# Winograd-style operand sums for paired contraction tiles: scratch placement, slot reuse and trip timing in the input projection

A Trainium2 kernel in Tile, reviewed for correctness before it was run.

## The reference

~~~python
import jax, jax.numpy as jnp
from jax import lax
import numpy as np
D_MODEL = 4096
BATCH = 1
SEQ = 256
DEPTH = 1
MIX_WIDTH = D_MODEL
CONV_WIDTH = MIX_WIDTH // 2
ATTN_WIDTH = MIX_WIDTH - CONV_WIDTH
HEAD_DIM = 128
N_Q_HEADS = ATTN_WIDTH // HEAD_DIM
N_KV_HEADS = max(1, N_Q_HEADS // 4)
GQA_GROUP = N_Q_HEADS // N_KV_HEADS
KV_WIDTH = N_KV_HEADS * HEAD_DIM
WINDOW = 128
BLOCK = 128
DN_ALPHA = (2.0 * DEPTH) ** 0.25
DN_BETA = (8.0 * DEPTH) ** -0.25
LN_EPS = 1e-5
NEG_INF = -1e30
OFF_CB = 0
OFF_CC = OFF_CB + CONV_WIDTH
OFF_CH = OFF_CC + CONV_WIDTH
OFF_CZ = OFF_CH + CONV_WIDTH
OFF_Q = OFF_CZ + CONV_WIDTH
OFF_K = OFF_Q + ATTN_WIDTH
OFF_V = OFF_K + KV_WIDTH
OFF_AZ = OFF_V + KV_WIDTH
PROJ_WIDTH = OFF_AZ + ATTN_WIDTH
kernel_name = "hybrid_shortconv_swa_deepnorm_encoder"
def layer_norm(x, g, b):
    xf = x.astype(jnp.float32)
    mu = jnp.mean(xf, axis=-1, keepdims=True)
    var = jnp.mean(jnp.square(xf - mu), axis=-1, keepdims=True)
    y = (xf - mu) * lax.rsqrt(var + LN_EPS) * g.astype(jnp.float32) + b.astype(jnp.float32)
    return y.astype(x.dtype)
def alibi_slopes(n_heads):
    h = jnp.arange(1, n_heads + 1, dtype=jnp.float32)
    return jnp.exp2(-8.0 * h / n_heads)
def centred_short_conv(u, w):
    up = jnp.pad(u, ((0, 0), (1, 1), (0, 0)))
    return up[:, :-2] * w[0] + up[:, 1:-1] * w[1] + up[:, 2:] * w[2]
def banded_window_attention(q, k, v, sink):
    b, s, _ = q.shape
    nb = s // BLOCK
    qb = q.reshape(b, nb, BLOCK, N_KV_HEADS, GQA_GROUP, HEAD_DIM).astype(jnp.float32)
    def band(t):
        t = t.reshape(b, nb, BLOCK, N_KV_HEADS, HEAD_DIM).astype(jnp.float32)
        tp = jnp.pad(t, ((0, 0), (1, 1), (0, 0), (0, 0), (0, 0)))
        return jnp.concatenate([tp[:, :-2], tp[:, 1:-1], tp[:, 2:]], axis=2)
    kb, vb = band(k), band(v)
    scores = jnp.einsum("bnqhgd,bnkhd->bnhgqk", qb, kb) * (HEAD_DIM ** -0.5)
    blk = jnp.arange(nb, dtype=jnp.int32)[:, None]
    q_pos = blk * BLOCK + jnp.arange(BLOCK, dtype=jnp.int32)[None, :]
    k_pos = (blk - 1) * BLOCK + jnp.arange(3 * BLOCK, dtype=jnp.int32)[None, :]
    dist = jnp.abs(q_pos[:, :, None] - k_pos[:, None, :])
    valid = (dist <= WINDOW) & (k_pos[:, None, :] >= 0) & (k_pos[:, None, :] < s)
    slopes = alibi_slopes(N_Q_HEADS).reshape(N_KV_HEADS, GQA_GROUP)
    bias = -slopes[None, None, :, :, None, None] * dist[None, :, None, None].astype(jnp.float32)
    scores = jnp.where(valid[None, :, None, None], scores + bias, NEG_INF)
    sink_l = sink.astype(jnp.float32).reshape(1, 1, N_KV_HEADS, GQA_GROUP, 1, 1)
    m = jnp.maximum(jnp.max(scores, axis=-1, keepdims=True), sink_l)
    p = jnp.exp(scores - m)
    denom = jnp.sum(p, axis=-1, keepdims=True) + jnp.exp(sink_l - m)
    out = jnp.einsum("bnhgqk,bnkhd->bnqhgd", p / denom, vb)
    return out.reshape(b, s, ATTN_WIDTH).astype(q.dtype)
def hybrid_layer(x, w_in, conv_w, sink, w_out, ln_g, ln_b):
    p = x @ w_in
    c_b = p[..., OFF_CB:OFF_CC]
    c_c = p[..., OFF_CC:OFF_CH]
    c_h = p[..., OFF_CH:OFF_CZ]
    c_z = p[..., OFF_CZ:OFF_Q]
    a_q = p[..., OFF_Q:OFF_K]
    a_k = p[..., OFF_K:OFF_V]
    a_v = p[..., OFF_V:OFF_AZ]
    a_z = p[..., OFF_AZ:PROJ_WIDTH]
    y_conv = c_b * centred_short_conv(c_c * c_h, conv_w) * jax.nn.silu(c_z)
    y_attn = banded_window_attention(a_q, a_k, a_v, sink) * jax.nn.silu(a_z)
    y = jnp.concatenate([y_conv, y_attn], axis=-1) @ w_out
    return layer_norm(DN_ALPHA * x + y, ln_g, ln_b)
def setup_inputs(seed: int = 0) -> dict:
    key = jax.random.key(seed)
    ks = jax.random.split(key, 10)
    x = jax.random.normal(ks[0], (BATCH, SEQ, D_MODEL), jnp.float32)
    emb_ln_g = 1.0 + 0.02 * jax.random.normal(ks[1], (D_MODEL,), jnp.float32)
    emb_ln_b = 0.02 * jax.random.normal(ks[2], (D_MODEL,), jnp.float32)
    col_scale = (jnp.ones((PROJ_WIDTH,), jnp.float32)
                 .at[OFF_CH:OFF_CZ].set(DN_BETA)
                 .at[OFF_V:OFF_AZ].set(DN_BETA))
    w_in = (jax.random.normal(ks[3], (DEPTH, D_MODEL, PROJ_WIDTH), jnp.float32)
            * (D_MODEL ** -0.5) * col_scale)
    conv_w = jax.random.normal(ks[4], (DEPTH, 3, CONV_WIDTH), jnp.float32) * (3.0 ** -0.5)
    sink = 0.5 * jax.random.normal(ks[5], (DEPTH, N_Q_HEADS), jnp.float32)
    w_out = (jax.random.normal(ks[6], (DEPTH, MIX_WIDTH, D_MODEL), jnp.float32)
             * (MIX_WIDTH ** -0.5) * DN_BETA)
    ln_g = 1.0 + 0.02 * jax.random.normal(ks[7], (DEPTH, D_MODEL), jnp.float32)
    ln_b = 0.02 * jax.random.normal(ks[8], (DEPTH, D_MODEL), jnp.float32)
    return {"x": x, "emb_ln_g": emb_ln_g, "emb_ln_b": emb_ln_b, "w_in": w_in,
            "conv_w": conv_w, "sink": sink, "w_out": w_out, "ln_g": ln_g, "ln_b": ln_b}
def reference(x, emb_ln_g, emb_ln_b, w_in, conv_w, sink, w_out, ln_g, ln_b):
    h = layer_norm(x, emb_ln_g, emb_ln_b)
    for l in range(DEPTH):
        h = hybrid_layer(h, w_in[l], conv_w[l], sink[l], w_out[l], ln_g[l], ln_b[l])
    return h
_drawn_inputs = setup_inputs
def setup_inputs(seed=0):
    import zlib
    import numpy as np
    out = dict(_drawn_inputs(seed))
    spreads = {}
    factors = {'emb_ln_g': 2.707, 'emb_ln_b': 2.752, 'sink': 64.0, 'ln_g': 7.968, 'ln_b': 7.991}
    for name, (base, spread) in spreads.items():
        noise = np.random.default_rng([zlib.crc32(name.encode()), seed]).standard_normal(out[name].shape)
        drawn = base * np.exp(spread * noise) if base else spread * noise
        out[name] = __import__('jax').numpy.asarray(drawn.astype(out[name].dtype))
    for name, factor in factors.items():
        out[name] = (out[name] * factor).astype(out[name].dtype)
    return out
~~~

## The kernel before

This version deadlocked:

~~~text
DeadlockException: Deadlock detected!
Tile xs_695 (needed by I-696, InstTensorTensor from kernel.py::461) is waiting for a slot of tag 'wraw4' of pool 'psc' (bufs=1); all of that tag's slots are held by wraw4_665.
Tile wraw_740 (needed by I-741, InstDMACopy from kernel.py::102) is waiting for a slot of tag 'wraw' (without tag= or offset=, a tile's tag is its name) of pool 'wpool' (bufs=3); all of that tag's slots are held by wraw_605, wraw_635, wraw_710.
If the tiles on a line above must be live at the same time, raise bufs= for their tag or give some of them another tag.
  line 789, in kernel: with _tile.TileContext(nc) as tc:
~~~

~~~python
import math
from contextlib import ExitStack
import concourse.bass as bass
import concourse.tile as tile
from concourse import mybir
from concourse._compat import with_exitstack
F32 = mybir.dt.float32
F32R = mybir.dt.float32r
AF = mybir.ActivationFunctionType
ALU = mybir.AluOpType
AX = mybir.AxisListType
P = 128
D = 4096
S = 256
KT = D // P
HEADS = 16
GROUP = 4
CONV_T = 16
WINDOW = 128
LN_EPS = 1e-5
ALPHA = 2.0 ** 0.25
NEG = -1e32
HK = KT // 2
PIECE = HK * P
CHUNKS = [512] * 7 + [256] * 2
Y_ORDER = list(range(16, 32)) + list(range(16))
C_CB, C_CC, C_CH, C_CZ, C_Q, C_K, C_V, C_AZ = 0, 4, 8, 12, 16, 20, 21, 22
NG = HEADS // GROUP
W = 512
PK = PIECE // W
NPC = KT // PK
IN_ORDER = [C_K, C_V]
for _g in range(NG):
    IN_ORDER += [C_AZ + _g, C_Q + _g]
for _c in range(NG):
    IN_ORDER += [C_CC + _c, C_CH + _c, C_CZ + _c, C_CB + _c]
HW = W // 2
HT = S // 2
PAIRS = [0, 0] + [4] * 11 + [6] * (len(IN_ORDER) - 14) + [0]
N_SC = 4
ORDERS = {0: "s" * 8, 4: "sSsSssSsSs", 6: "sSsSSsSsSSs"}
def units(ci):
    q, p, us = 2 * PAIRS[ci] // PK, 0, []
    for u in ORDERS[PAIRS[ci]]:
        if u == "s":
            us.append(("in", ci, q))
            q += 1
        else:
            us.append(("pair", ci, p))
            p += 1
    assert q == NPC and p == PAIRS[ci]
    return us
IN_STEPS = [u for ci in range(len(IN_ORDER)) for u in units(ci)]
IN_PIECES = [u[1:] for u in IN_STEPS if u[0] == "in"]
IN_PAIRS = [u[1:] for u in IN_STEPS if u[0] == "pair"]
N_IN = len(IN_STEPS)
@with_exitstack
def encoder_kernel(ctx: ExitStack, tc: tile.TileContext, x, emb_g, emb_b, wi, ws, conv_w, sink, wo, ln_g, ln_b, out):
    nc = tc.nc
    PSUM = bass.MemoryType.PSUM
    const = ctx.enter_context(tc.tile_pool(name="const", bufs=1))
    wpool = ctx.enter_context(tc.tile_pool(name="wpool", bufs=3))
    small = ctx.enter_context(tc.tile_pool(name="small", bufs=4))
    ps_acc = ctx.enter_context(tc.tile_pool(name="ps_acc", bufs=4, space=PSUM))
    pps = ExitStack()
    ps_att = pps.enter_context(tc.tile_pool(name="ps_att", bufs=4, space=PSUM))
    ps_p = None
    dram = ctx.enter_context(tc.tile_pool(name="dram", bufs=1, space=bass.MemoryType.DRAM))
    yd = [dram.tile([P, GROUP, S], F32, name=f"yd{q}") for q in range(NPC - 1)]
    ctx.enter_context(tc.manual_schedule())
    steps = list(IN_STEPS)
    chunks = []
    c0 = 0
    for w in CHUNKS:
        pk = PIECE // w
        chunks.append((c0, w, pk, len(steps)))
        for q in range(KT // pk):
            steps.append(("out", c0 * KT // PIECE, q))
        c0 += w
    raw, wh, wl = {}, {}, {}
    psc = pc = None
    n_raw = 0
    def raw_tile(kind):
        nonlocal n_raw
        if kind == "pair" and pc is not None:
            return pc.tile([P, PIECE], F32, name="praw", bufs=3)
        if psc is None or kind == "out":
            return wpool.tile([P, PIECE], F32, name="wraw")
        n_raw += 1
        if n_raw % 4 == 0:
            return psc.tile([P, PIECE], F32, name="wraw4")
        return wpool.tile([P, PIECE], F32, name="wraw")
    def load(j, to=None):
        if j >= len(steps):
            return
        kind, a, b = steps[j]
        if to is None:
            to = raw[j] = raw_tile(kind)
        if kind == "pair":
            nc.sync.dma_start(out=to[:, 0:4 * HW], in_=ws[IN_PAIRS.index((a, b))])
        else:
            nc.sync.dma_start(out=to, in_=wi[IN_PIECES.index((a, b))] if kind == "in" else wo[a + b])
    def sums(j):
        if j >= len(steps) or steps[j][0] != "pair":
            return
        r = raw[j].rearrange("p (b w) -> p b w", w=HW)
        nc.vector.tensor_tensor(r[:, 4:6, :], r[:, 1:3, :], r[:, 0:1, :].to_broadcast([P, 2, HW]), op=ALU.add)
        nc.vector.tensor_tensor(r[:, 6, :], r[:, 5, :], r[:, 1, :], op=ALU.add)
        nc.vector.tensor_tensor(r[:, 7, :], r[:, 6, :], r[:, 3, :], op=ALU.add)
    def part(j, t):
        return t[:, HW:] if steps[j][0] == "pair" else t
    def split_hi(j):
        over = j == len(steps) - 1
        wh[j] = wpool.tile([P, PIECE], F32R, name="whi", tag="wraw" if over else "whi")
        nc.scalar.activation(part(j, wh[j]), part(j, raw[j]), AF.Copy)
    def split_lo(j):
        over = j == len(steps) - 1
        wl[j] = wpool.tile([P, PIECE], F32R, name="wlo", tag="wraw" if over else "wlo")
        nc.vector.tensor_tensor(part(j, wl[j]), part(j, raw.pop(j)), part(j, wh[j]).bitcast(F32), op=ALU.subtract)
    def split(j):
        if j < len(steps):
            split_hi(j)
            split_lo(j)
    ident = const.tile([P, P], F32, name="ident")
    nc.gpsimd.memset(ident, 1.0)
    nc.gpsimd.affine_select(ident, ident, pattern=[[1, P]], base=0, channel_multiplier=-1,
                            compare_op=ALU.is_equal, fill=0.0)
    g_c = const.tile([P, KT], F32, name="g_c")
    b_c = const.tile([P, KT], F32, name="b_c")
    cw = const.tile([P, CONV_T, 3], F32, name="cw")
    sk = const.tile([P, HEADS], F32, name="sk")
    xT = const.tile([P, KT, 2 * S], F32R, name="xT")
    musd = const.tile([P, 2, 4], F32, name="musd")
    eps_t = const.tile([P, 1], F32, name="eps_t")
    nc.vector.memset(eps_t, LN_EPS)
    acc = {}
    def mm(j):
        _, ci, q = steps[j]
        hi, lo = wh.pop(j), wl.pop(j)
        first = j == 0 or steps[j - 1][1] != ci
        last = j == N_IN - 1 or steps[j + 1][1] != ci
        for k in range(PK):
            kt = q * PK + k
            for i in range(2):
                if first and k == 0:
                    acc[ci, i] = ps_acc.tile([P, W], F32, name="acc")
                a = acc[ci, i]
                xh, xl = xT[:, kt, i * P:(i + 1) * P], xT[:, kt, S + i * P:S + (i + 1) * P]
                hk, lk = hi[:, k * W:(k + 1) * W], lo[:, k * W:(k + 1) * W]
                nc.tensor.matmul(a, xh, hk, start=(first and k == 0), stop=False)
                nc.tensor.matmul(a, xh, lk, start=False, stop=False)
                nc.tensor.matmul(a, xl, hk, start=False, stop=(last and k == PK - 1))
    pacc, SC = {}, []
    def mm_pair(j):
        _, ci, p = steps[j]
        hi, lo = (t.pop(j).rearrange("p (b w) -> p b w", w=HW) for t in (wh, wl))
        last = p == PAIRS[ci] - 1
        if p == 0:
            for k in range(2):
                pacc[ci, k] = ps_p.tile([P, 2, HW], F32, name="pacc")
        a, b = 2 * p, 2 * p + 1
        x = lambda kt, i: (xT[:, kt, i * HT:(i + 1) * HT], xT[:, kt, (2 + i) * HT:(3 + i) * HT])
        S, k = SC[p // N_SC], p % N_SC
        sc = lambda n: (S[:, k, 0, n, :], S[:, k, 1, n, :])
        p0, p1, c0, c1 = pacc[ci, 0], pacc[ci, 1], acc[ci, 0], acc[ci, 1]
        for (ah, al), w, o, opens, closes in (
                (x(a, 0), 2, p0[:, 0, :], True, False), (x(b, 0), 3, c0[:, 0:HW], False, False),
                (sc(2), 1, c0[:, HW:W], False, False), (x(b, 1), 7, c1[:, 0:HW], False, False),
                (sc(0), 5, p1[:, 1, :], True, False), (x(a, 1), 6, p0[:, 1, :], False, True),
                (sc(1), 4, p1[:, 0, :], False, True)):
            nc.tensor.matmul(o, ah, hi[:, w, :], start=(opens and p == 0), stop=False)
            nc.tensor.matmul(o, ah, lo[:, w, :], start=False, stop=False)
            nc.tensor.matmul(o, al, hi[:, w, :], start=False, stop=(closes and last))
    def small_chain(dst, w):
        sd = small.tile([P, w], F32, name="sd")
        nc.scalar.activation(sd, dst[:, :, 1], AF.Sqrt, bias=eps_t)
        v = small.tile([P, w], F32, name="v")
        nc.vector.tensor_scalar(v, dst[:, :, 1], LN_EPS, -0.5, op0=ALU.add, op1=ALU.mult)
        y0 = small.tile([P, w], F32, name="y0")
        nc.vector.reciprocal(y0, sd)
        t = small.tile([P, w], F32, name="t")
        nc.vector.tensor_tensor(t, y0, y0, op=ALU.mult)
        nc.vector.tensor_tensor(t, t, v, op=ALU.mult)
        nc.vector.scalar_tensor_tensor(dst[:, :, 2], t, 1.5, y0, op0=ALU.add, op1=ALU.mult)
        nc.vector.scalar_tensor_tensor(dst[:, :, 3], dst[:, :, 0], -1.0, dst[:, :, 2], op0=ALU.mult, op1=ALU.mult)
    with tc.tile_pool(name="pro", bufs=1) as pro:
        warm = small.tile([P, 1], F32, name="sd")
        nc.scalar.activation(warm, eps_t, AF.Sqrt)
        xs = [pro.tile([P, D], F32, name=f"x{i}") for i in range(2)]
        hT = pro.tile([P, KT, S], F32, name="hT")
        def x_load(i):
            for c0, c1 in ((0, 1024), (1024, 2048), (2048, 3072), (3072, 3584), (3584, 4096)):
                nc.sync.dma_start(out=xs[i][:, c0:c1], in_=x[i * P:(i + 1) * P, c0:c1])
        first = [wpool.tile([P, PIECE], F32, name=f"first{j}", tag="whi") for j in range(2)]
        x_load(0)
        nc.sync.dma_start(out=g_c, in_=emb_g)
        nc.sync.dma_start(out=b_c, in_=emb_b)
        load(0, first[0])
        load(1, first[1])
        x_load(1)
        for j in range(2, 4):
            load(j)
        nc.sync.dma_start(out=cw, in_=conv_w)
        nc.sync.dma_start(out=sk, in_=bass.AP(tensor=sink.tensor, offset=sink.offset, ap=[[0, P], [1, HEADS]]))
        load(4)
        NQ = KT // 4
        st = [pro.tile([P, NQ, 6], F32, name=f"st{i}") for i in range(2)]
        def stats(i, c):
            nc.vector.bn_stats(st[i][:, c, :], xs[i][:, c * 512:(c + 1) * 512])
        def stats_end(i):
            nc.vector.bn_aggr(musd[:, i, 0:2], st[i])
            small_chain(musd[:, i:i + 1, :], 1)
        def norm(i, q):
            sl = slice(q * 512, (q + 1) * 512)
            nc.vector.tensor_scalar(xs[i][:, sl], xs[i][:, sl], musd[:, i, 0:1], musd[:, i, 2:3],
                                    op0=ALU.subtract, op1=ALU.mult)
        def transp(i, q, pool, name):
            pt = pool.tile([P, 4, P], F32, name=name)
            for k in range(4):
                kt = q * 4 + k
                nc.tensor.transpose(pt[:, k, :], xs[i][:, kt * P:(kt + 1) * P], ident)
            return pt
        def turned1(i, q, pt):
            for k in range(4):
                kt = q * 4 + k
                nc.scalar.activation(hT[:, kt, i * P:(i + 1) * P], pt[:, k, :], AF.Identity, scale=g_c[:, kt:kt + 1],
                                     bias=b_c[:, kt:kt + 1])
        pair = {}
        def transp2(q, tiles=(0, 1)):
            for half in range(2):
                if tiles[0] == 0:
                    pair[q, half] = ps_att.tile([P, 2, S], F32, name="att")
                for k in range(2):
                    kt = q * 4 + half * 2 + k
                    for i in tiles:
                        nc.tensor.transpose(pair[q, half][:, k, i * P:(i + 1) * P], xs[i][:, kt * P:(kt + 1) * P],
                                            ident)
        def turned2(q):
            for half in range(2):
                pt = pair.pop((q, half))
                for k in range(2):
                    kt = q * 4 + half * 2 + k
                    nc.scalar.activation(hT[:, kt, :], pt[:, k, :], AF.Identity, scale=g_c[:, kt:kt + 1],
                                         bias=b_c[:, kt:kt + 1])
        for i in range(2):
            acc[0, i] = ps_acc.tile([P, W], F32, name="acc")
        def first_mm(q, i):
            for k in range(PK):
                kt = q * PK + k
                nc.tensor.matmul(acc[0, i], hT[:, kt, i * P:(i + 1) * P], first[q][:, k * W:(k + 1) * W],
                                 start=(kt == 0), stop=False)
        def x_split(q):
            sl = slice(q * 4, q * 4 + 4)
            nc.vector.tensor_copy(xT[:, sl, 0:S], hT[:, sl, :])
            nc.vector.tensor_tensor(xT[:, sl, S:2 * S], hT[:, sl, :], xT[:, sl, 0:S].bitcast(F32), op=ALU.subtract)
        for c in range(NQ):
            stats(0, c)
        stats_end(0)
        wu = ps_att.tile([P, 512], F32, name="att")
        for _ in range(2):
            nc.tensor.matmul(wu, ident, xs[0][:, 3072:3584], start=True, stop=True)
        t0 = []
        for q in range(2):
            norm(0, q)
            t0.append(transp(0, q, ps_att, "att"))
        for q in range(2):
            turned1(0, q, t0[q])
            first_mm(q, 0)
        for q in range(2, NQ):
            norm(0, q)
        for c in range(NQ):
            stats(1, c)
        transp2(2, (0,))
        transp2(3, (0,))
        stats_end(1)
        split_hi(2)
        for q in range(NQ):
            norm(1, q)
        t1 = [transp(1, q, ps_acc, "acc") for q in range(2)]
        transp2(2, (1,))
        turned1(1, 0, t1[0])
        first_mm(0, 1)
        transp2(3, (1,))
        turned1(1, 1, t1[1])
        first_mm(1, 1)
        turned2(2)
        split_lo(2)
        load(5)
        x_split(2)
        turned2(3)
        x_split(3)
        split(3)
        load(6)
        transp2(4)
        mm(2)
        turned2(4)
        x_split(4)
        split(4)
        load(7)
        transp2(5)
        mm(3)
        turned2(5)
        x_split(5)
        split(5)
        load(8)
        transp2(6)
        mm(4)
        turned2(6)
        x_split(6)
        split(6)
        load(9)
        transp2(7)
        mm(5)
        turned2(7)
        x_split(7)
        split(7)
        load(10)
        mm(6)
        split(8)
        load(11)
        x_split(0)
        split(9)
        load(12)
        x_split(1)
    n_pro = 7
    tab = const.tile([P, 2, S], F32, name="tab")
    ph, phs = ExitStack(), ExitStack()
    psc = phs.enter_context(tc.tile_pool(name="psc", bufs=1))
    SC.append(psc.tile([P, N_SC, 2, 3, HT], F32R, name="SC0"))
    e_tile = lambda: psc.tile([P, 2, 2, HW], F32, name="e")
    pa = ph.enter_context(tc.tile_pool(name="pa", bufs=1))
    pps.close()
    ps_att = pps.enter_context(tc.tile_pool(name="ps_att2", bufs=2, space=PSUM))
    ps_p = pps.enter_context(tc.tile_pool(name="ps_p", bufs=2, space=PSUM))
    def build_tab():
        ti = pa.tile([P, 2, S], F32, name="ti", tag="s")
        nc.gpsimd.iota(ti, pattern=[[-P, 2], [1, S]], base=0, channel_multiplier=-1,
                       allow_small_or_imprecise_dtypes=True)
        tf = pa.tile([P, 2, S], F32, name="tf", tag="p", bufs=2)
        nc.vector.tensor_scalar(tf, ti, -1.0, None, op0=ALU.mult)
        nc.vector.tensor_tensor(tf, tf, ti, op=ALU.max)
        nc.vector.tensor_scalar(ti, tf, float(WINDOW), NEG, op0=ALU.is_gt, op1=ALU.mult)
        nc.vector.tensor_tensor(tab, ti, tf, op=ALU.subtract)
    def token_tile(pool, name, ci, func, scale=1.0):
        t = pool.tile([P, 2, W], F32, name=name, tag="tm")
        for i in range(2):
            nc.scalar.activation(t[:, i, :], acc.pop((ci, i)), func, scale=scale)
        return t
    def turned(t):
        return [turned_bank(t, b) for b in range(2)]
    def turned_bank(t, b):
        ps = ps_att.tile([P, 2, S], F32, name="att")
        for c in range(2):
            for i in range(2):
                nc.tensor.transpose(ps[:, c, i * P:(i + 1) * P], t[:, i, (2 * b + c) * P:(2 * b + c + 1) * P], ident)
        return ps
    def halves(hi, lo, src):
        nc.scalar.activation(hi, src, AF.Copy)
        nc.vector.tensor_tensor(lo, src, hi.bitcast(F32), op=ALU.subtract)
    st_ = {}
    kT = pa.tile([P, NG, 2, S], F32R, name="kT")
    v = pa.tile([P, 2, 2, W], F32R, name="v")
    def end_k(ci, g):
        st_["k"] = token_tile(pa, "k", ci, AF.Copy)
    def k_turn(g):
        for b, ps in enumerate(turned(st_.pop("k"))):
            halves(kT[:, 2 * b:2 * b + 2, 0, :], kT[:, 2 * b:2 * b + 2, 1, :], ps)
    def end_v(ci, g):
        for i in range(2):
            halves(v[:, i, 0, :], v[:, i, 1, :], acc.pop((ci, i)))
    def end_z(ci, g):
        st_["z"] = whole_tile(pa, "z", ci, AF.Silu)
    def z_tr(b):
        if b == 0:
            st_["zT"] = pa.tile([P, GROUP, S], F32, name="zT")
        nc.scalar.activation(st_["zT"][:, 2 * b:2 * b + 2, :], turned_bank(st_["z"], b), AF.Copy)
    def end_q(ci, g):
        st_["q"] = whole_tile(pa, "q", ci, AF.Copy, P ** -0.5)
    def q_tr(b):
        ps = st_["qps"] = turned_bank(st_["q"], b)
        q = st_["qhl"] = pa.tile([P, 2, 2, S], F32R, name="qhl")
        nc.scalar.activation(q[:, 0, :, :], ps, AF.Copy)
    def q_lo(b):
        q = st_["qhl"]
        nc.vector.tensor_tensor(q[:, 1, :, :], st_.pop("qps"), q[:, 0, :, :].bitcast(F32), op=ALU.subtract)
    def scores(h):
        g, a = h // GROUP, h % 2
        q = st_["qhl"]
        s_ps = st_["s", h] = ps_att.tile([P, 2, S], F32, name="att")
        for b in range(2):
            o = s_ps[:, b, :]
            qh, ql = q[:, 0, a, b * P:(b + 1) * P], q[:, 1, a, b * P:(b + 1) * P]
            nc.tensor.matmul(o, qh, kT[:, g, 0, :], start=True, stop=False)
            nc.tensor.matmul(o, qh, kT[:, g, 1, :], start=False, stop=False)
            nc.tensor.matmul(o, ql, kT[:, g, 0, :], start=False, stop=True)
    def exps(h):
        slope = 2.0 ** (-8.0 * (h + 1) / HEADS)
        s = pa.tile([P, 2, S], F32, name="s")
        nc.vector.scalar_tensor_tensor(s, tab, slope, st_.pop(("s", h)), op0=ALU.mult, op1=ALU.add)
        m = small.tile([P, 2], F32, name="m")
        nc.vector.tensor_reduce(m, s, axis=AX.X, op=ALU.max)
        nm = small.tile([P, 2], F32, name="nm")
        nc.vector.tensor_scalar(nm, m, sk[:, h:h + 1], -1.0, op0=ALU.max, op1=ALU.mult)
        p = pa.tile([P, 2, S], F32, name="p", bufs=2)
        den = small.tile([P, 2], F32, name="den")
        es = small.tile([P, 2], F32, name="es")
        for b in range(2):
            nc.scalar.activation(p[:, b, :], s[:, b, :], AF.Exp, bias=nm[:, b:b + 1], accum_out=den[:, b:b + 1])
        nc.scalar.activation(es, nm, AF.Exp, bias=sk[:, h:h + 1])
        st_["p", h] = p, den, es
    def norms(h):
        p, den, es = st_["p", h]
        nc.vector.tensor_tensor(den, den, es, op=ALU.add)
        rd = small.tile([P, 2], F32, name="rd")
        nc.vector.reciprocal(rd, den)
        for b in range(2):
            nc.scalar.activation(p[:, b, :], p[:, b, :], AF.Identity, scale=rd[:, b:b + 1])
    def p_tr(h):
        p = st_.pop(("p", h))[0]
        t_ps = ps_att.tile([P, 2, S], F32, name="att")
        for kb in range(2):
            for b in range(2):
                nc.tensor.transpose(t_ps[:, kb, b * P:(b + 1) * P], p[:, b, kb * P:(kb + 1) * P], ident)
        t = pa.tile([P, 2, 2, S], F32R, name="pT")
        nc.scalar.activation(t[:, 0, :, :], t_ps, AF.Copy)
        st_["pT", h] = t, t_ps
    def p_lo(h):
        t, t_ps = st_["pT", h]
        nc.vector.tensor_tensor(t[:, 1, :, :], t_ps, t[:, 0, :, :].bitcast(F32), op=ALU.subtract)
    def pv(h):
        t, g = st_.pop(("pT", h))[0], h // GROUP
        o_ps = st_["o", h] = ps_att.tile([P, S], F32, name="att")
        for kb in range(2):
            vh, vl = v[:, kb, 0, g * P:(g + 1) * P], v[:, kb, 1, g * P:(g + 1) * P]
            nc.tensor.matmul(o_ps, vh, t[:, 0, kb, :], start=(kb == 0), stop=False)
            nc.tensor.matmul(o_ps, vh, t[:, 1, kb, :], start=False, stop=False)
            nc.tensor.matmul(o_ps, vl, t[:, 0, kb, :], start=False, stop=(kb == 1))
    def out_z(h):
        if h % GROUP == 0:
            st_["ya"] = pa.tile([P, GROUP, S], F32, name="ya")
        nc.vector.tensor_tensor(st_["ya"][:, h % GROUP, :], st_.pop(("o", h)), st_["zT"][:, h % GROUP, :], op=ALU.mult)
        if h % GROUP == GROUP - 1:
            nc.sync.dma_start(out=yd[h // GROUP], in_=st_["ya"])
    HEAD_STEPS = [(1, q_tr, 0), (2, q_lo, 0), (3, scores, 0), (4, scores, 1), (4, exps, 0), (5, q_tr, 1), (5, exps, 1),
                  (5, norms, 0), (6, p_tr, 0), (6, q_lo, 1), (6, norms, 1), (7, scores, 2), (7, p_lo, 0)]
    SPREAD = [(8, pv, 0), (8, exps, 2), (9, p_tr, 1), (9, out_z, 0), (9, norms, 2), (10, scores, 3), (10, p_lo, 1),
              (11, pv, 1), (11, exps, 3), (12, p_tr, 2), (12, out_z, 1), (12, norms, 3), (13, p_lo, 2), (14, pv, 2),
              (14, p_tr, 3), (15, out_z, 2), (15, p_lo, 3), (16, pv, 3), (17, out_z, 3)]
    DENSE = [(8, pv, 0), (8, p_tr, 1), (8, exps, 2), (9, scores, 3), (9, out_z, 0), (9, p_lo, 1), (9, norms, 2),
             (10, pv, 1), (10, p_tr, 2), (10, exps, 3), (11, out_z, 1), (11, p_lo, 2), (11, norms, 3), (12, pv, 2),
             (12, p_tr, 3), (13, out_z, 2), (13, p_lo, 3), (14, pv, 3), (15, out_z, 3)]
    def open_pc():
        nonlocal pc
        ph.close()
        pc = ph.enter_context(tc.tile_pool(name="pc", bufs=1))
        SC.append(pc.tile([P, 6 - N_SC, 2, 3, HT], F32R, name="SC1"))
    def x_sums(p0, n, t):
        xf = t[:, 0:2 * n * S].rearrange("p (r k t) -> p r k t", r=n, k=2)
        for r in range(n):
            kt = 2 * (p0 + r)
            nc.vector.tensor_tensor(xf[:, r, :, :], xT[:, kt:kt + 2, 0:S].bitcast(F32),
                                    xT[:, kt:kt + 2, S:2 * S].bitcast(F32), op=ALU.add)
        a11, a12, a21, a22 = (xf[:, :, k, i * HT:(i + 1) * HT] for i in range(2) for k in range(2))
        s = t[:, 2 * n * S:4 * n * S].rearrange("p (r k t) -> p r k t", r=n, k=4)
        for k, o0, o1, op in ((0, a21, a22, ALU.subtract), (3, s[:, :, 0, :], a11, ALU.subtract),
                              (1, a11, a21, ALU.subtract), (2, a12, s[:, :, 3, :], ALU.add)):
            nc.vector.tensor_tensor(s[:, :, k, :], o0, o1, op=op)
        for r in range(n):
            c, k = SC[(p0 + r) // N_SC], (p0 + r) % N_SC
            halves(c[:, k, 0, :, :], c[:, k, 1, :, :], s[:, r, 0:3, :])
            x = xT[:, 2 * (p0 + r), :]
            halves(x[:, HT:2 * HT], x[:, 3 * HT:4 * HT], s[:, r, 3, :])
    def pair_sums(ci):
        e = st_["e", ci] = e_tile()
        p0, p1 = (pacc.pop((ci, k)) for k in range(2))
        nc.scalar.activation(e[:, 0, 0, :], p0[:, 0, :], AF.Copy)
        u = e[:, 1, 0, :]
        nc.vector.tensor_tensor(u, e[:, 0, 0, :], p0[:, 1, :], op=ALU.add)
        nc.vector.tensor_tensor(e[:, 0, 1, :], p1[:, 1, :], u, op=ALU.subtract)
        nc.vector.tensor_tensor(u, u, p1[:, 0, :], op=ALU.add)
        nc.vector.tensor_tensor(e[:, 1, 1, :], p1[:, 1, :], e[:, 1, 0, :], op=ALU.subtract)
    def whole(t, ci):
        e = st_.pop(("e", ci))
        for i in range(2):
            nc.vector.tensor_tensor(t[:, i, :], acc.pop((ci, i)), e[:, i, :, :].rearrange("p b w -> p (b w)"),
                                    op=ALU.add)
    def whole_tile(pool, name, ci, func, scale=1.0):
        if ("e", ci) not in st_:
            return token_tile(pool, name, ci, func, scale)
        t = pool.tile([P, 2, W], F32, name=name, tag="tm")
        whole(t, ci)
        if func is not AF.Copy or scale != 1.0:
            nc.scalar.activation(t, t, func, scale=scale)
        return t
    def factor(name, ci):
        u = pc.tile([P, 2, W], F32, name=name, tag="ug")
        if ("e", ci) in st_:
            whole(u, ci)
        else:
            for i in range(2):
                nc.scalar.activation(u[:, i, :], acc.pop((ci, i)), AF.Copy)
        return u
    def product(key, other):
        u = st_[key]
        nc.vector.tensor_tensor(u, u, st_[other], op=ALU.mult)
    def end_cc(ci, c):
        st_["c"] = whole_tile(pc, "cc", ci, AF.Copy)
    def end_ch(ci, c):
        st_["u"] = factor("u", ci)
    def conv_tr(c, b):
        if b == 0:
            st_["t"] = [pc.tile([P, 2, S], F32, name=f"t{k}") for k in range(2)]
        ps = st_["ps", b] = turned_bank(st_["u"], b)
        for a in range(2):
            k = 4 * c + 2 * b + a
            nc.scalar.activation(st_["t"][b][:, a, :], ps[:, a, :], AF.Identity, scale=cw[:, k, 1:2])
    def conv_mul(c, b):
        ps = st_.pop(("ps", b))
        for a in range(2):
            k, d, u = 4 * c + 2 * b + a, st_["t"][b][:, a, :], ps[:, a, :]
            nc.vector.scalar_tensor_tensor(d[:, 1:S], u[:, 0:S - 1], cw[:, k, 0:1], d[:, 1:S],
                                           op0=ALU.mult, op1=ALU.add)
            nc.vector.scalar_tensor_tensor(d[:, 0:S - 1], u[:, 1:S], cw[:, k, 2:3], d[:, 0:S - 1],
                                           op0=ALU.mult, op1=ALU.add)
    def end_cz(ci, c):
        st_["s"] = whole_tile(pc, "sz", ci, AF.Silu)
    def end_cb(ci, c):
        st_["g"] = factor("g", ci)
    def gate_tr(c, b):
        st_["ps", b] = turned_bank(st_["g"], b)
    def gate_mul(c, b):
        y = st_["t"][b]
        nc.vector.tensor_tensor(y, st_.pop(("ps", b)), y, op=ALU.mult)
        if c < NG - 1:
            nc.sync.dma_start(out=yd[NG + c][:, 2 * b:2 * b + 2, :], in_=y)
    def y_load(q):
        t = st_["y", q] = pc.tile([P, GROUP, S], F32, name="yl", tag="praw", bufs=3)
        nc.sync.dma_start(out=t, in_=yd[q])
    def y_split(q):
        d = xT[:, 4 * q:4 * q + 4, :]
        if q < NPC - 1:
            halves(d[:, :, 0:S], d[:, :, S:2 * S], st_.pop(("y", q)))
        else:
            for b in range(2):
                halves(d[:, 2 * b:2 * b + 2, 0:S], d[:, 2 * b:2 * b + 2, S:2 * S], st_["t"][b])
    build_tab()
    later = {}
    def at(j, fn, *a):
        later.setdefault(j, []).append((fn, a))
    ENDS = [(C_AZ, end_z), (C_V, end_v), (C_K, end_k), (C_Q, end_q), (C_CZ, end_cz), (C_CH, end_ch), (C_CC, end_cc),
            (C_CB, end_cb)]
    def chunk_end(j, ci):
        c0, fn = next((c, f) for c, f in ENDS if IN_ORDER[ci] >= c)
        g = IN_ORDER[ci] - c0
        fn(ci, g)
        if fn is end_k:
            at(j + 1, k_turn, g)
        if fn is end_z:
            at(j + 7, z_tr, 0)
            at(j + 8, z_tr, 1)
        if fn is end_q:
            h = g * GROUP
            for t, f, a in HEAD_STEPS + (SPREAD if g < NG - 1 else DENSE):
                at(j + t, f, a if f in (q_tr, q_lo) else h + a)
        if fn in (end_ch, end_cb):
            key, other, tr, mul = ("u", "c", conv_tr, conv_mul) if fn is end_ch else ("g", "s", gate_tr, gate_mul)
            if ci < len(IN_ORDER) - 1:
                at(j + 2, product, key, other)
                for t, f, b in ((4, tr, 0), (5, tr, 1), (5, mul, 0), (7, mul, 1)):
                    at(j + t, f, g, b)
            else:
                product(key, other)
                for f in (tr, mul):
                    for b in range(2):
                        at(j + 1, f, g, b)
    c_ch0 = IN_ORDER.index(C_CH)
    nxt = n_pro + 6
    for j in range(n_pro, N_IN):
        kind, ci, q = steps[j]
        mm_pair(j) if kind == "pair" else mm(j)
        for fn, a in later.pop(j, []):
            fn(*a)
        if ci == len(IN_ORDER) - 1:
            if q < NPC - 1:
                y_load(q)
            if q:
                y_split(q - 1)
        if kind == "pair" and q == PAIRS[ci] - 1:
            at(j + 1, pair_sums, ci)
        if ci == 1 and q in (3, 5):
            x_sums(q - 3, 2, psc.tile([P, 2048], F32, name="xs", tag="wraw4"))
        if steps[j + 1][1] != ci or j == N_IN - 1:
            if ci == c_ch0 - 1:
                at(j + 7, open_pc)
                at(j + 9, chunk_end, j + 9, ci)
            elif PAIRS[ci]:
                at(j + 1, chunk_end, j + 1, ci)
            else:
                chunk_end(j, ci)
            if ci == c_ch0:
                for k in range(2):
                    at(j + 2 + 5 * k, lambda k: x_sums(N_SC + k, 1, pc.tile([P, PIECE], F32, name="xs", tag="praw", bufs=3)), k)
        while nxt <= j + (7 if PAIRS[steps[min(nxt, N_IN - 1)][1]] == 6 else 6):
            load(nxt)
            nxt += 1
        sums(j + 4)
        split(j + 3)
    ncs = len(chunks)
    res = {}
    p2 = R = st2 = ms2 = rows = t5 = lhs5 = None
    def bcast(src, a, n):
        return bass.AP(tensor=src.tensor, offset=src.offset + a, ap=[[0, P], [1, n]])
    emb_gr, emb_br = ctx_rows["g"], ctx_rows["b"]
    def open_p2():
        nonlocal p2, R, st2, ms2, rows, t5, lhs5, ps_att, psc
        ph.close()
        phs.close()
        psc = None
        pps.close()
        ps_att = ctx.enter_context(tc.tile_pool(name="ps_att3", bufs=4, space=PSUM))
        p2 = ctx.enter_context(tc.tile_pool(name="p2", bufs=1))
        R = p2.tile([P, 2, D], F32, name="R")
        st2 = [p2.tile([P, ncs, 6], F32, name=f"s2{i}") for i in range(2)]
        ms2 = p2.tile([P, 2, 4], F32, name="ms2")
        rows = p2.tile([P, D], F32R, name="rows")
        t5 = p2.tile([P, 2, P], F32, name="t5")
        nc.vector.memset(t5, 0.0)
        nc.vector.memset(t5[:, :, 3:5], 1.0)
        lhs5 = p2.tile([P, 2, P], F32R, name="lhs5")
    def build_rows():
        for src, slots_h, slot_l in ((ln_g, (0, 1), 2), (ln_b, (3,), 4)):
            w = p2.tile([KT, P], F32, name="lnw")
            nc.sync.dma_start(out=w, in_=src.rearrange("(a b) -> a b", b=P))
            hl = p2.tile([KT, 2, P], F32R, name="lnhl")
            nc.vector.tensor_copy(hl[:, 0, :], w)
            nc.vector.tensor_tensor(hl[:, 1, :], w, hl[:, 0, :].bitcast(F32), op=ALU.subtract)
            for r in slots_h:
                nc.sync.dma_start(out=rows[r:r + 1, :].bitcast(F32), in_=hl[:, 0, :].bitcast(F32))
            nc.sync.dma_start(out=rows[slot_l:slot_l + 1, :].bitcast(F32), in_=hl[:, 1, :].bitcast(F32))
    def res_load(n):
        if n >= ncs:
            return
        c0, w, _, _ = chunks[n]
        t = "z" if n == ncs - 1 else ""
        gb = p2.tile([P, 3, w], F32, name="gb" + t)
        xc = p2.tile([P, 2, w], F32, name="xc" + t)
        nc.sync.dma_start(out=gb[:, 0, :], in_=bcast(emb_gr, c0, w))
        nc.sync.dma_start(out=gb[:, 1, :], in_=bcast(emb_br, c0, w))
        nc.sync.dma_start(out=gb[:, 2, :], in_=bcast(ln_g, c0, w))
        for i in range(2):
            nc.sync.dma_start(out=xc[:, i, :], in_=x[i * P:(i + 1) * P, c0:c0 + w])
        res[n] = gb, xc
    def residual(n):
        gb, xc = res[n]
        for i in range(2):
            nc.vector.tensor_scalar(xc[:, i, :], xc[:, i, :], musd[:, i, 0:1], musd[:, i, 2:3],
                                    op0=ALU.subtract, op1=ALU.mult)
            nc.vector.tensor_tensor(xc[:, i, :], xc[:, i, :], gb[:, 0, :], op=ALU.mult)
            nc.vector.tensor_tensor(xc[:, i, :], xc[:, i, :], gb[:, 1, :], op=ALU.add)
    oacc = {}
    def mm_out(j, n, halves, k0=0, k1=None):
        c0, w, pk, j0 = chunks[n]
        hi, lo = wh[j], wl[j]
        for k in range(k0, k1 or pk):
            s = (j - j0) * pk + k
            for i in halves:
                if s == 0:
                    oacc[n, i] = ps_acc.tile([P, 512], F32, name="acc")[:, 0:w]
                o = oacc[n, i]
                yh, yl = xT[:, s, i * P:(i + 1) * P], xT[:, s, S + i * P:S + (i + 1) * P]
                hk, lk = hi[:, k * w:(k + 1) * w], lo[:, k * w:(k + 1) * w]
                nc.tensor.matmul(o, yh, hk, start=(s == 0), stop=False)
                nc.tensor.matmul(o, yh, lk, start=False, stop=False)
                nc.tensor.matmul(o, yl, hk, start=False, stop=(s == KT - 1))
    def end_out(n, i):
        c0, w, _, _ = chunks[n]
        r = R[:, i, c0:c0 + w]
        nc.vector.scalar_tensor_tensor(r, res[n][1][:, i, :], ALPHA, oacc.pop((n, i)), op0=ALU.mult, op1=ALU.add)
        nc.vector.bn_stats(st2[i][:, n, :], r)
        return r
    def end_out2(n, i, r):
        nc.vector.tensor_tensor(r, r, res[n][0][:, 2, :], op=ALU.mult)
    def finish_lhs(n, i):
        r = end_out(n, i)
        nc.vector.bn_aggr(ms2[:, i, 0:2], st2[i])
        small_chain(ms2[:, i:i + 1, :], 1)
        ch = small.tile([P, 1], F32R, name="ch")
        c = ms2[:, i, 3:4]
        nc.vector.tensor_copy(ch, c)
        nc.vector.tensor_tensor(t5[:, i, 1:2], c, ch.bitcast(F32), op=ALU.subtract)
        nc.vector.tensor_copy(t5[:, i, 0:3:2], ch.bitcast(F32).to_broadcast([P, 2]))
        end_out2(n, i, r)
    def finish_tr(i):
        tp = ps_att.tile([P, P], F32, name="att")
        nc.tensor.transpose(tp, t5[:, i, :], ident)
        nc.scalar.activation(lhs5[0:5, i, :], tp[0:5, :], AF.Copy)
    def finish_out(i, cs):
        for c in cs:
            sl = slice(c * 512, (c + 1) * 512)
            sh = ps_att.tile([P, 512], F32, name="att")
            nc.tensor.matmul(sh, lhs5[0:5, i, :], rows[0:5, sl], start=True, stop=True)
            nc.vector.scalar_tensor_tensor(R[:, i, sl], R[:, i, sl], ms2[:, i, 2:3], sh, op0=ALU.mult, op1=ALU.add)
            if c % 2 == 1 and c < 7 or c >= 6:
                s0 = c if c >= 6 else c - 1
                sl = slice(s0 * 512, (c + 1) * 512)
                (nc.sync if c % 4 == 1 or c == 6 else nc.scalar).dma_start(out=out[i * P:(i + 1) * P, sl], in_=R[:, i, sl])
    for n, (c0, w, pk, j0) in enumerate(chunks):
        npc = KT // pk
        for q in range(npc):
            j = j0 + q
            mm_out(j, n, (0,) if n == ncs - 1 else (0, 1))
            for fn, a in later.pop(j, []):
                fn(*a)
            if j == N_IN:
                y_split(NPC - 1)
            if j == N_IN + 1:
                open_p2()
                res_load(0)
            load(j + 6)
            if j + 3 < len(steps) - 1:
                split(j + 3)
            if j + 4 == len(steps) - 1:
                split(j + 4)
            if q == (0 if n == ncs - 1 else 5 if n == 0 else min(2, npc - 1)):
                residual(n)
            if n == 1 and q == 4:
                build_rows()
                nc.scalar.activation(small.tile([P, 1], F32, name="sd"), eps_t, AF.Sqrt)
            if n == ncs - 3 and q == 4:
                res_load(ncs - 1)
        if n < ncs - 1:
            for i in range(2):
                end_out2(n, i, end_out(n, i))
            if n + 1 < ncs - 1:
                res_load(n + 1)
    last_mm = chunks[-1][3]
    n = ncs - 1
    finish_lhs(n, 0)
    mm_out(last_mm, n, (1,))
    mm_out(last_mm + 1, n, (1,))
    finish_tr(0)
    mm_out(last_mm + 2, n, (1,), 0, 2)
    finish_out(0, range(0, 4))
    mm_out(last_mm + 2, n, (1,), 2, 8)
    mm_out(last_mm + 3, n, (1,), 0, 1)
    finish_out(0, range(4, 8))
    mm_out(last_mm + 3, n, (1,), 1, 8)
    finish_lhs(n, 1)
    finish_tr(1)
    finish_out(1, range(8))
ctx_rows = {}
_OUTS = [((S, D), 'float32')]
def kernel(**inputs):
    import numpy as _np
    import concourse.bacc as _bacc
    import concourse.tile as _tile
    from concourse import mybir as _mybir
    from concourse.bass_utils import run_bass_kernel_spmd as _run
    a = {k: _np.asarray(v) for k, v in inputs.items()}
    col = lambda v: _np.ascontiguousarray(v.reshape(KT, P).T)
    w_in = a["w_in"].reshape(KT, P, len(IN_ORDER), W)[:, :, IN_ORDER]
    wi = _np.stack([w_in[q * PK:(q + 1) * PK, :, ci].transpose(1, 0, 2).reshape(P, PIECE) for ci, q in IN_PIECES])
    ws = _np.stack([_np.stack([w_in[2 * p + k, :, ci, h * HW:(h + 1) * HW] for k, h in ((0, 1), (1, 1), (0, 0), (1, 0))],
                              axis=1).reshape(P, 4 * HW) for ci, p in IN_PAIRS])
    wo4 = a["w_out"].reshape(KT, P, D)[Y_ORDER].transpose(1, 0, 2)
    cuts = _np.cumsum([0] + CHUNKS)
    wo = _np.concatenate([wo4[:, :, c0:c1].reshape(P, -1) for c0, c1 in zip(cuts[:-1], cuts[1:])], axis=1)
    wo = _np.ascontiguousarray(wo.reshape(P, -1, PIECE).transpose(1, 0, 2))
    arrays = {
        "x": _np.ascontiguousarray(a["x"].reshape(S, D)),
        "emb_g": col(a["emb_ln_g"]),
        "emb_b": col(a["emb_ln_b"]),
        "wi": wi,
        "ws": ws,
        "conv_w": _np.ascontiguousarray(a["conv_w"].reshape(3, CONV_T, P).transpose(2, 1, 0)),
        "sink": _np.ascontiguousarray(a["sink"].reshape(HEADS)),
        "wo": wo,
        "ln_g": _np.ascontiguousarray(a["ln_g"].reshape(D)),
        "ln_b": _np.ascontiguousarray(a["ln_b"].reshape(D)),
        "emb_g_row": _np.ascontiguousarray(a["emb_ln_g"].reshape(D)),
        "emb_b_row": _np.ascontiguousarray(a["emb_ln_b"].reshape(D)),
    }
    nc = _bacc.Bacc("TRN2", target_bir_lowering=False, num_devices=1)
    ap = {}
    for k, v in arrays.items():
        ap[k] = nc.dram_tensor(f"in_{k}", v.shape, _mybir.dt.from_np(v.dtype), kind="ExternalInput").ap()
    o = nc.dram_tensor("out_0", (S, D), _mybir.dt.float32, kind="ExternalOutput").ap()
    ctx_rows["g"], ctx_rows["b"] = ap["emb_g_row"], ap["emb_b_row"]
    with _tile.TileContext(nc) as tc:
        encoder_kernel(tc, ap["x"], ap["emb_g"], ap["emb_b"], ap["wi"], ap["ws"], ap["conv_w"], ap["sink"], ap["wo"],
                       ap["ln_g"], ap["ln_b"], o)
    r = _run(nc, [{f"in_{k}": v for k, v in arrays.items()}], core_ids=[0])
    return r.results[0]["out_0"].reshape(1, S, D)
~~~

## The change

The input projection replaces some pairs of contraction tiles by a seven-product 2x2 block scheme, which needs sums of the normalised activations. This version builds those sums one pair at a time, using a [P, 4*S] scratch tile that shares the `ya` slot of pool `pa`, idle until the first attention head finishes. The four early pairs are spread over pieces 2 to 5 of the V chunk, and the two later pairs still use a `praw` slot of `pc`. Weight tiles in `wraw4` therefore no longer compete with the scratch.

~~~diff
--- before.py
+++ after.py
@@ -453,24 +453,20 @@
         nonlocal pc
         ph.close()
         pc = ph.enter_context(tc.tile_pool(name="pc", bufs=1))
         SC.append(pc.tile([P, 6 - N_SC, 2, 3, HT], F32R, name="SC1"))
-    def x_sums(p0, n, t):
-        xf = t[:, 0:2 * n * S].rearrange("p (r k t) -> p r k t", r=n, k=2)
-        for r in range(n):
-            kt = 2 * (p0 + r)
-            nc.vector.tensor_tensor(xf[:, r, :, :], xT[:, kt:kt + 2, 0:S].bitcast(F32),
-                                    xT[:, kt:kt + 2, S:2 * S].bitcast(F32), op=ALU.add)
-        a11, a12, a21, a22 = (xf[:, :, k, i * HT:(i + 1) * HT] for i in range(2) for k in range(2))
-        s = t[:, 2 * n * S:4 * n * S].rearrange("p (r k t) -> p r k t", r=n, k=4)
-        for k, o0, o1, op in ((0, a21, a22, ALU.subtract), (3, s[:, :, 0, :], a11, ALU.subtract),
-                              (1, a11, a21, ALU.subtract), (2, a12, s[:, :, 3, :], ALU.add)):
-            nc.vector.tensor_tensor(s[:, :, k, :], o0, o1, op=op)
-        for r in range(n):
-            c, k = SC[(p0 + r) // N_SC], (p0 + r) % N_SC
-            halves(c[:, k, 0, :, :], c[:, k, 1, :, :], s[:, r, 0:3, :])
-            x = xT[:, 2 * (p0 + r), :]
-            halves(x[:, HT:2 * HT], x[:, 3 * HT:4 * HT], s[:, r, 3, :])
+    def x_sums(p, t):
+        x = xT[:, 2 * p:2 * p + 2, :]
+        xf = t[:, 0:2 * S].rearrange("p (k t) -> p k t", k=2)
+        nc.vector.tensor_tensor(xf, x[:, :, 0:S].bitcast(F32), x[:, :, S:2 * S].bitcast(F32), op=ALU.add)
+        a11, a12, a21, a22 = (xf[:, k, i * HT:(i + 1) * HT] for i in range(2) for k in range(2))
+        s = t[:, 2 * S:4 * S].rearrange("p (k t) -> p k t", k=4)
+        for k, o0, o1, op in ((0, a21, a22, ALU.subtract), (3, s[:, 0, :], a11, ALU.subtract),
+                              (1, a11, a21, ALU.subtract), (2, a12, s[:, 3, :], ALU.add)):
+            nc.vector.tensor_tensor(s[:, k, :], o0, o1, op=op)
+        c, k = SC[p // N_SC], p % N_SC
+        halves(c[:, k, 0, :, :], c[:, k, 1, :, :], s[:, 0:3, :])
+        halves(x[:, 0, HT:2 * HT], x[:, 0, 3 * HT:4 * HT], s[:, 3, :])
     def pair_sums(ci):
         e = st_["e", ci] = e_tile()
         p0, p1 = (pacc.pop((ci, k)) for k in range(2))
         nc.scalar.activation(e[:, 0, 0, :], p0[:, 0, :], AF.Copy)
@@ -586,10 +582,10 @@
             if q:
                 y_split(q - 1)
         if kind == "pair" and q == PAIRS[ci] - 1:
             at(j + 1, pair_sums, ci)
-        if ci == 1 and q in (3, 5):
-            x_sums(q - 3, 2, psc.tile([P, 2048], F32, name="xs", tag="wraw4"))
+        if ci == 1 and 2 <= q < 2 + N_SC:
+            x_sums(q - 2, pa.tile([P, 4 * S], F32, name="xs", tag="ya"))
         if steps[j + 1][1] != ci or j == N_IN - 1:
             if ci == c_ch0 - 1:
                 at(j + 7, open_pc)
                 at(j + 9, chunk_end, j + 9, ci)
@@ -598,9 +594,9 @@
             else:
                 chunk_end(j, ci)
             if ci == c_ch0:
                 for k in range(2):
-                    at(j + 2 + 5 * k, lambda k: x_sums(N_SC + k, 1, pc.tile([P, PIECE], F32, name="xs", tag="praw", bufs=3)), k)
+                    at(j + 2 + 5 * k, lambda k: x_sums(N_SC + k, pc.tile([P, PIECE], F32, name="xs", tag="praw", bufs=3)), k)
         while nxt <= j + (7 if PAIRS[steps[min(nxt, N_IN - 1)][1]] == 6 else 6):
             load(nxt)
             nxt += 1
         sums(j + 4)
~~~

## The check

The check is the build for the chip, then a run in the instruction-level simulator with its race detector on. The run must end, and the outputs must be finite and agree with the reference within bounds. The ways it can end:

A. it passes
B. a data race: two accesses to the same memory (SBUF, PSUM or DRAM) that nothing orders, a PSUM bank conflict among them
C. a semaphore race: a wait that different increments can meet, or an increment or clear that is not ordered with a wait and can change what the wait sees
D. deadlock or hang: instructions wait on each other for ever, whether the build finds the cycle, the simulator stops, or the run times out
E. NaN or inf turns up in an output or on the way
F. wrong values: finite, but they differ from the reference by more than the check allows
G. a read of memory that was never written or still holds another tile's data, or an access out of bounds
H. the build refuses the kernel: no space, an operand or instruction that the hardware rules do not allow, or a check of the builder such as low-precision accumulation
I. the chip stops the program with an error

## The review, before the run

**Slots, the changed place.** The old `xs` shared `wraw4` with raw step 16, whose split runs at j=13, after the DVE instruction that wanted the slot at j=11. Now `x_sums(q - 2, pa.tile([P, 4 * S], F32, name="xs", tag="ya"))` runs at j=10..13. Each `xs` has its last reader inside its own `x_sums` call, so the next one waits only on earlier work. The first `ya` is written by `out_z(0)`, far later. The slot is 4096 bytes either way.

**Other slots.**
- Raw tiles: at `load(j+6)`, steps j+3..j+6 are live, in 3 `wraw` plus 1 `wraw4`. The first few loads wait for a split written just after them, which does not depend on them.
- `praw`: `x_sums(4)` and `x_sums(5)` meet at most two live raw pairs, and the 7-step lookahead peaks at three. Safe.
- `whi`/`wlo`: three live after `mm(j)`. Safe.
- `e`: chunk 10's is consumed at j+9, and chunk 11's is written at j+10. Safe.
- `acc`: two chunks of two banks. `pacc`: two banks, read by `pair_sums` before the next chunk's first pair. Safe.
- `ps_att2` under `DENSE`: `p_tr(1)` finds both banks held, but `exps(2)` frees one without needing it. No cycle.
- `open_pc` closes `pa` one step after the last `out_z`. Safe.

**Space.** `pa` and `pc` are each 43008 bytes. const + wpool + small + psc + pa is about 211264 of about 212,800. Tight, and unchanged by the diff.

**PSUM bits.** `p0[:, 0, :]` and `p1[:, 1, :]` open their banks with start. The other halves find their bits clear and overwrite, as the Trainium skill's page "PSUM — Partial Sum Buffer" describes. Pair writes into `acc` follow a plain piece that opened the bank, because every order starts with "s".

**Pair algebra.** With s0=A21-A22, s3=s0-A11, s1=A11-A21, s2=A12+s3 and weight sums B12+B22, B11+B12, B11+B12+B22 and the sum of all four, the seven products plus `pair_sums` give C11, C12, C21 and C22 correctly. Block 0 of the split weights is neither written nor read.

**Contents of `xT`, least trusted.** The scheme never needs A21 itself, so `halves(x[:, 0, HT:2 * HT], x[:, 0, 3 * HT:4 * HT], s[:, 3, :])` overwrites tokens 128..255 of tile 2p, hi and lo, with s3 = A21-A22-A11. Every later reader must treat that tile as part of a pair.

- Chunk 1: pieces 0 and 1 (tiles 0..7) are multiplied before the first `x_sums` at q=2. Safe.
- Chunks 2..12: tiles 0..7 are read only as pairs. Chunk 12 reads tiles 8..11 plainly at its first step, before `x_sums(4)`. Safe.
- Chunks 13..24: tiles 0..11 are read only as pairs. Safe.
- Chunk 25: `PAIRS` ends in `+ [0]`, so it runs eight plain pieces q=0..7 over all 32 tiles. `mm` reads `xT[:, kt, i * P:(i + 1) * P]` with i=1, which for kt = 0, 2, 4, 6, 8, 10 holds s3.

Nothing restores A21. Only `x_split`, `x_sums` and `y_split` write `xT`, and `y_split(0)` comes after `mm` of pieces 0 and 1. The host packs chunk 25's weights plainly. No `e` exists for it, so `factor("g", ci)` copies `acc` as it stands.

The last 512 columns of c_b, for tokens 128..255, are therefore off by -(A11+A22)·Wa over six tiles. That is a relative error of about sqrt(12/32) ≈ 0.6. It covers a quarter of the conv channels, and `w_out` spreads it over all 4096 outputs of those tokens: roughly a quarter of the output's size after the layer norm. All values stay finite. Tile orders every access, so no race or stale-slot report is expected first.

Chances: A 6%, B 2%, C 1%, D 8%, E 1%, F 77%, G 2%, H 3%, I 0%.
Forecast: F.

## The result

The version gave wrong values.

~~~text
output 0 (1, 256, 4096): relative error 1.919e-01 (under 2e-2 is asked for); farthest at (0, 194, 1844): -3.9249227046966553 for 15.854573249816895
~~~

## The repair

A later version passed the same check. Against the failing version:

~~~diff
--- before.py
+++ after.py
@@ -36,7 +36,7 @@
     IN_ORDER += [C_CC + _c, C_CH + _c, C_CZ + _c, C_CB + _c]
 HW = W // 2
 HT = S // 2
-PAIRS = [0, 0] + [4] * 11 + [6] * (len(IN_ORDER) - 14) + [0]
+PAIRS = [0, 0] + [4] * 11 + [6] * (len(IN_ORDER) - 13)
 N_SC = 4
 ORDERS = {0: "s" * 8, 4: "sSsSssSsSs", 6: "sSsSSsSsSSs"}
 def units(ci):
@@ -530,7 +530,11 @@
         if c < NG - 1:
             nc.sync.dma_start(out=yd[NG + c][:, 2 * b:2 * b + 2, :], in_=y)
     def y_load(q):
-        t = st_["y", q] = pc.tile([P, GROUP, S], F32, name="yl", tag="praw", bufs=3)
+        if q < 3:
+            t = pc.tile([P, GROUP, S], F32, name="yl", tag="ug")
+        else:
+            t = pc.tile([P, GROUP, S], F32, name="yl", tag="praw", bufs=3)
+        st_["y", q] = t
         nc.sync.dma_start(out=t, in_=yd[q])
     def y_split(q):
         d = xT[:, 4 * q:4 * q + 4, :]
@@ -560,27 +564,26 @@
                 at(j + t, f, a if f in (q_tr, q_lo) else h + a)
         if fn in (end_ch, end_cb):
             key, other, tr, mul = ("u", "c", conv_tr, conv_mul) if fn is end_ch else ("g", "s", gate_tr, gate_mul)
-            if ci < len(IN_ORDER) - 1:
+            last = ci == len(IN_ORDER) - 1
+            if last:
+                product(key, other)
+            else:
                 at(j + 2, product, key, other)
-                for t, f, b in ((4, tr, 0), (5, tr, 1), (5, mul, 0), (7, mul, 1)):
-                    at(j + t, f, g, b)
-            else:
-                product(key, other)
-                for f in (tr, mul):
-                    for b in range(2):
-                        at(j + 1, f, g, b)
+            for t, f, b in ((1, tr, 0), (1, tr, 1), (2, mul, 0), (2, mul, 1)) if last else (
+                    (4, tr, 0), (5, tr, 1), (5, mul, 0), (7, mul, 1)):
+                at(j + t, f, g, b)
     c_ch0 = IN_ORDER.index(C_CH)
     nxt = n_pro + 6
+    last0 = N_IN - len(ORDERS[PAIRS[-1]])
+    for q, (t0, t1) in enumerate(((3, 5), (5, 7), (8, 10), (9, 11), (10, 12), (11, 13), (12, 14), (None, 15))):
+        if t0:
+            at(last0 + t0, y_load, q)
+        at(last0 + t1, y_split, q)
     for j in range(n_pro, N_IN):
         kind, ci, q = steps[j]
         mm_pair(j) if kind == "pair" else mm(j)
         for fn, a in later.pop(j, []):
             fn(*a)
-        if ci == len(IN_ORDER) - 1:
-            if q < NPC - 1:
-                y_load(q)
-            if q:
-                y_split(q - 1)
         if kind == "pair" and q == PAIRS[ci] - 1:
             at(j + 1, pair_sums, ci)
         if ci == 1 and 2 <= q < 2 + N_SC:
@@ -707,9 +710,7 @@
             mm_out(j, n, (0,) if n == ncs - 1 else (0, 1))
             for fn, a in later.pop(j, []):
                 fn(*a)
-            if j == N_IN:
-                y_split(NPC - 1)
-            if j == N_IN + 1:
+            if j == N_IN + 4:
                 open_p2()
                 res_load(0)
             load(j + 6)
@@ -717,7 +718,7 @@
                 split(j + 3)
             if j + 4 == len(steps) - 1:
                 split(j + 4)
-            if q == (0 if n == ncs - 1 else 5 if n == 0 else min(2, npc - 1)):
+            if q == (0 if n == ncs - 1 else 7 if n == 0 else min(2, npc - 1)):
                 residual(n)
             if n == 1 and q == 4:
                 build_rows()
@@ -729,6 +730,7 @@
                 end_out2(n, i, end_out(n, i))
             if n + 1 < ncs - 1:
                 res_load(n + 1)
+    assert not later
     last_mm = chunks[-1][3]
     n = ncs - 1
     finish_lhs(n, 0)
~~~

## Which parts matter

Each of these was run through the same check:

- the repair without its part at lines 533 to 533 (from `t = st_["y", q] = pc.tile([P, GROUP, S], F32, name="yl", tag="praw", b`) of the failing version: passed the check
- the repair without its part at lines 720 to 732 (from `if q == (0 if n == ncs - 1 else 5 if n == 0 else min(2, npc - 1)):`) of the failing version: passed the check
- only the part of the repair at lines 563 to 574 (from `if ci < len(IN_ORDER) - 1:`) of the failing version: was refused by the build ("AssertionError: assertion failed: !self.released /   line 790, in kernel: encoder_kernel(tc, ap["x"], ap["emb_g"], ap["emb_b"], ap["wi"], ap["ws"], ap["conv_w"], ap["sink"], ap["wo"], /   line 713, in encoder_kernel: fn(*a)")
- only the part of the repair at lines 710 to 712 (from `if j == N_IN:`) of the failing version: gave wrong values ("output 0 (1, 256, 4096): relative error 4.919e-01 (under 2e-2 is asked for); farthest at (0, 65, 3827): 19.264835357666016 for -10.245851516723633")
- the repair without its part at lines 39 to 39 (from `PAIRS = [0, 0] + [4] * 11 + [6] * (len(IN_ORDER) - 14) + [0]`) of the failing version: deadlocked ("DeadlockException: Deadlock detected! /   line 787, in kernel: with _tile.TileContext(nc) as tc:")
- the repair without its part at lines 563 to 574 (from `if ci < len(IN_ORDER) - 1:`) of the failing version: gave wrong values ("output 0 (1, 256, 4096): relative error 1.186e+00 (under 2e-2 is asked for); farthest at (0, 192, 1701): 21.470447540283203 for -34.34799575805664")

## Why

**The fault.** `PAIRS = [0, 0] + [4] * 11 + [6] * (len(IN_ORDER) - 14) + [0]` disagrees with `halves(x[:, 0, HT:2 * HT], x[:, 0, 3 * HT:4 * HT], s[:, 3, :])`. `IN_ORDER` has 26 chunks: 0 and 1 are plain, 2 to 12 use four pairs, 13 to 24 use six, and 25 is plain again.

For each pair p, `x_sums` overwrites tokens 128 to 255 of tile 2p in `xT`, hi and lo, with s3 = A21 - A22 - A11. By chunk 25 this has been done to tiles 0, 2, 4, 6, 8 and 10. Chunk 25 then runs `mm` over all 32 tiles against plainly packed weights, and its i=1 half reads s3 where A21 should be. `y_split(0)` writes tiles 0 to 3 only after pieces 0 and 1 have been multiplied, so nothing restores A21.

The result is that 512 columns of c_b are off by -(A11 + A22)·W over six tiles, for half the tokens. A rough estimate gives a quarter of the output's size on those tokens, or about 0.18 over all. The tool reports 1.919e-01, and its farthest point is token 194, inside the damaged half. Everything is ordered and finite, so only the comparison can object.

The `PAIRS` line stands unchanged in the earlier version, and its `x_sums` makes the same overwrite with other indexing; the deadlock hid both. The change to `x_sums` removed the deadlock and did not create this fault.

**The repair.** The cure is `[6] * (len(IN_ORDER) - 13)`: chunk 25 becomes a pair chunk, so from its overwrite until `y_split` refills it, tile 2p is read only by `mm_pair`, which expects s3. This is a real cure.

Most of the rest follows from it. Chunk 25 now has 11 steps in another tile order, and its `chunk_end` runs one step after its last step. So `y_load` and `y_split` move to a table counted from `last0`, the gate steps shift, and `open_p2` waits until N_IN + 4, when the last `y_split` has run.

**What the runs of parts show.**
- The `ug` slot for early `yl` tiles (line 533) and the part with `residual` and `assert not later` (720 to 732) are not needed one at a time: each was left out alone, and the check passed.
- Lines 563 to 574 include the new table. Without it, 1.186e+00 came out: by the diff, the loop's own loads and splits are gone too, so y never reaches `xT`. Alone, it was refused. By count, `y_load(4)` lands at N_IN + 2, after `open_p2` closed `pc`.
- Lines 710 to 712 alone give 4.919e-01: they drop `y_split(NPC - 1)`, so the last four tiles of y never reach `xT`.
- Without line 39, the table runs past `open_p2` and the build deadlocks.

**Not settled.** No run isolates line 39: its removal deadlocked before any values could be compared, and it was not run alone. That deadlock's message names no tile. The wrong columns of c_b were not printed.

## On a chip

The chip would multiply the same wrong operand, and this fault raises no error, because the operand in `xT` is wrong by the kernel's own arithmetic and program order. This rests on the code; no chip run is shown.

## The review in hindsight

The review was right in letter and cause. The deciding step was to treat the overwrite of A21 as a change of meaning of the tile and then list every later reader: chunks 2 to 12, 13 to 24, and finally "Chunk 25: `PAIRS` ends in `+ [0]`". Checking that only `x_split`, `x_sums` and `y_split` write `xT`, and that `y_split(0)` comes after pieces 0 and 1, closed the hope that something restores it.

Its size estimate, a quarter on the damaged tokens, agrees with the reported 1.919e-01 over all tokens. Its account of the removed deadlock also held: this version was built and ran to the end.

One omission: it did not say that the fault had been in the deadlocked version all along: the `PAIRS` line lies outside the diff, and the diff only re-indexes the `halves` line. The space total was given without its addends; the build accepted the kernel, which does not confirm the number.

## What to carry to other kernels

When a kernel overwrites an operand in place with a derived value, list every later reader of those bytes to the end of the program and check that each expects the new meaning; special first and last trips deserve the closest look. When a change cures a deadlock, review the unchanged lines too, since the deadlocked version gave no results to compare. Changing the step count of a phase also moves every event counted from its end, such as loads, splits and pool closings: in the runs above, parts of such a repair gave a refusal, a deadlock or other wrong values.
